# A change to a kernel

A Trainium2 kernel in Tile. Each change is traced through the code before it is run; then its result is given, and at the end why.

## The inputs

From the reference program:

~~~python
D_MODEL = 1024
BATCH = 1
SEQ = 256
DEPTH = 1
PLE_DIM = 256
D_FF = 2816
MLA_HEADS = 8
MLA_NOPE = 64
MLA_ROPE = 32
MLA_QK = MLA_NOPE + MLA_ROPE
MLA_V = 64
MLA_Q_RANK = 256
MLA_KV_RANK = 128
ROPE_THETA = 10000.0
DIFF_HEADS = 4
DIFF_QK = 64
DIFF_V = 2 * DIFF_QK
MIX_WIDTH = MLA_HEADS * MLA_V + DIFF_HEADS * DIFF_V
IN_SIZES = (MLA_Q_RANK, MLA_KV_RANK, MLA_ROPE,
            DIFF_HEADS * 2 * DIFF_QK, DIFF_HEADS * 2 * DIFF_QK, DIFF_HEADS * DIFF_V)
N_IN = sum(IN_SIZES)
IN_OFFSETS = [int(v) for v in np.cumsum(IN_SIZES)[:-1]]
Q_BLOCK = 128
EPS = 1e-6
DEPTH_2 = 2
N_EVEN = (DEPTH_2 + 1) // 2
N_ODD = DEPTH_2 // 2
HG_HEADS = 4
HG_DK = 128
HG_DV = 128
HG_WIDTH = HG_HEADS * HG_DK
HG_CHUNK = 32
CV_CH = D_MODEL - HG_HEADS * HG_DV
CV_K = 31
IN_COLS = 4 * HG_WIDTH + 2 * CV_CH
POOL_WINDOWS = (2, 4, 8, 16)
POOL_GROUPS = len(POOL_WINDOWS)
POOL_CH = D_MODEL // POOL_GROUPS
MEM_LEN = 256
XA_HEADS = 4
XA_DH = D_MODEL // XA_HEADS
LN_EPS = 1e-5
RMS_EPS = 1e-6
def setup_inputs(seed=0):
    out = dict(first_inputs(seed))
    for name, value in second_inputs(seed + 1).items():
        if name != "x":
            out[name + "_2"] = value
    return out
def setup_inputs(seed=0):
    import zlib
    import numpy as np
    out = dict(_drawn_inputs(seed))
    spreads = {}
    factors = {'g_ffn1': 5.415,
     'g_mix': 3.133,
     'g_q_lat': 8.0,
     'g_kv_lat': 8.0,
     'g_mla_q': 8.0,
     'g_mla_k': 8.0,
     'g_diff_q': 6.005,
     'g_diff_k': 6.309,
     'g_diff_sub': 5.774,
     'g_ffn2': 7.943,
     'g_ple_in': 8.0,
     'b_ple_gate': 8.0,
     'g_ple_out': 6.263,
     'lb_param_2': 6.795,
     'mem_ln_g_2': 8.0,
     'mem_ln_b_2': 5.492,
     'hg_norm_g_2': 8.0,
     'cv_b_2': 64.0,
     'cv_ln_g_2': 64.0,
     'cv_ln_b_2': 64.0,
     'pool_scale_2': 8.0}
    for name, (base, spread) in spreads.items():
        noise = np.random.default_rng([zlib.crc32(name.encode()), seed]).standard_normal(out[name].shape)
        drawn = base * np.exp(spread * noise) if base else spread * noise
        out[name] = __import__('jax').numpy.asarray(drawn.astype(out[name].dtype))
    for name, factor in factors.items():
        out[name] = (out[name] * factor).astype(out[name].dtype)
    return out
~~~

## The kernel

This version passes the check below. Parts that the changes do not touch are left out, as marked.

~~~python
import math
from collections import deque
import numpy as np
import concourse.bass as bass
import concourse.tile as tile
from concourse import mybir
F32 = mybir.dt.float32
F32R = mybir.dt.float32r
U32 = mybir.dt.uint32
AF = mybir.ActivationFunctionType
ALU = mybir.AluOpType
AX = mybir.AxisListType
P = 128
T = 256
D = 1024
NB = D // P
DFF = 2816
NF = DFF // P
RMS_EPS = 1e-6
LN_EPS = 1e-5
ALPHA = 4.0 ** 0.25
LAM_INIT = 0.2
LOOK_HI = 3
# ... lines 24 to 30 stand in the diff
    return np.asarray(a).reshape(-1, P).T
def rows(a):
    v = np.asarray(a).reshape(1, -1)
    return np.broadcast_to(v, (P, v.shape[1]))
# ... lines 35 to 57 left out
VEC_COLS = dict(g_ffn1=8, g_mix=8, g_ffn2=8, g_ple_in=8, b_ple_gate=8, g_ple_out=8, g_q_lat=2,
                g_kv_lat=1, g_diff_sub=1, hg_norm_g_2=4, cv_b_2=4, cv_ln_g_2=4, cv_ln_b_2=4,
                pool_scale_2=8, mem_ln_g_2=8, mem_ln_b_2=8, ln_mix_g_2=16, ln_mix_b_2=16,
                ln_xa_g_2=16, ln_xa_b_2=16, ln_ffn_g_2=16, ln_ffn_b_2=16, lb_param_2=12,
# ... lines 62 to 71 left out
    same = (i[:, None] // 32) == (i[None, :] // 32)
# ... lines 73 to 86 left out
    bias = np.stack([-(2.0 ** (-8.0 * (h + 1) / 4)) * dist for h in range(4)])
# ... lines 88 to 103 left out
NULL = Null()
class Net:
    def __init__(self, tc=None, aps=None, order=None, dbg=None):
        self.dry = tc is None
        self.order = [] if self.dry else order
        self.packers = {}
        self.pos = 0
        self.prepped = 0
        self.rested = 0
        self.delayed = []
        self.half = {}
        self.loaded = 0
        self.ready = {}
        self.raws = {}
        self.bg = deque()
        self.dbg = dbg
        if self.dry:
            self.nc = self.tc = NULL
            self.aps = {k: NULL for k in ("xT", "pT", "memT", "vec", "const", "bias", "wts", "out")}
            self.pe = self.ve = self.ac = self.po = NULL
        else:
            self.tc, self.nc, self.aps = tc, tc.nc, aps
            self.pe, self.ve, self.ac, self.po = (
                tc.nc.tensor, tc.nc.vector, tc.nc.scalar, tc.nc.gpsimd)
            self.chunks = chunks_of(order)
            self.chunk_of = {}
# ... lines 130 to 137 stand in the diff
        return NULL if self.dry else self.pst.tile([P, w], F32, name=name, tag="st%d" % w, bufs=ST_BUFS[w])
    def ps(self, name):
        return NULL if self.dry else self.pps.tile([P, 512], F32, name=name, tag="ps", bufs=8)
    def vec(self, name, c=0, n=1):
        a = VEC_AT[name] + c
        return self.vt[:, a:a + n]
    def get(self, name, u, width):
        if self.bg:
            try:
                next(self.bg[0])
            except StopIteration:
                self.bg.popleft()
        if self.dry:
            self.order.append((name, u, width))
            return NULL, NULL
        p = self.pos
        assert self.order[p] == (name, u, width), (self.order[p], name, u)
        while self.prepped < min(p + 1 + LOOK_HI, len(self.order)):
            self.prep_hi(self.prepped)
            self.prepped += 1
        while self.rested < min(p + 1 + LOOK_LO, len(self.order)):
            self.prep_lo(self.rested)
            self.rested += 1
        self.pos += 1
        self.tick()
        return self.ready.pop(p)
    def later(self, *fns):
        if self.dry:
            for f in fns:
                f()
# ... lines 168 to 174 stand in the diff
        while self.delayed:
            self.tick()
    def prep_hi(self, i):
        c = self.chunk_of[i]
        while self.loaded < min(c + RAW_BUFS, len(self.chunks)):
            n = self.loaded
            units, at, width = self.chunks[n]
            raw = self.praw.tile([P, 2048], F32, name="raw", tag="raw", bufs=RAW_BUFS)
            src = self.aps["wts"][at:at + P * width].rearrange("(p c) -> p c", p=P)
            self.nc.sync.dma_start(out=raw[:, :width], in_=src)
            self.raws[n] = raw
            self.loaded += 1
        units, _, _ = self.chunks[c]
        off = sum(self.order[j][2] for j in units if j < i)
        w = self.order[i][2]
        raw = self.raws[c][:, off:off + w]
        hi = self.pw.tile([P, 1024], F32R, name="hi", tag="hi", bufs=W_BUFS)
        self.ac.copy(hi[:, :w], raw)
        self.half[i] = (raw, hi)
    def prep_lo(self, i):
        raw, hi = self.half.pop(i)
        w = self.order[i][2]
        lo = self.pw.tile([P, 1024], F32R, name="lo", tag="lo", bufs=W_BUFS)
        self.ve.tensor_tensor(lo[:, :w], raw, hi[:, :w].bitcast(F32), ALU.subtract)
        self.ready[i] = (hi, lo)
    def flush_bg(self):
        while self.bg:
            for _ in self.bg.popleft():
# ... lines 203 to 209 stand in the diff
        seen = set()
        self.packers[name] = lambda inp, u: np.concatenate(
            [src(inp, j, k) for j, k in tiles[8 * u:8 * u + 8]], axis=1)
# ... lines 213 to 231 stand in the diff
    def stream_B(self, name, K, N, kper, src, x, evac, step=None):
        self.packers[name] = lambda inp, u: np.concatenate(
            [src(inp, u * kper + i) for i in range(kper)], axis=1)
        acc = [self.ps("accB"), self.ps("accB")]
        for u in range(K // kper):
            hi, lo = self.get(name, u, kper * N)
            for i in range(kper):
                k = u * kper + i
                xk = x(k) if callable(x) else x[k]
# ... lines 241 to 252 left out
    def split(self, src, gain=None, name="xs"):
        xs = self.Tt(name, F32R)
        self.split_into(xs, src, gain)
        return xs
    def split_later(self, src, name="xs"):
        xs = self.Tt(name, F32R)
        hi = xs[:, :T]
# ... lines 260 to 262 left out
    def split_into(self, xs, src, gain=None):
        hi = xs[:, :T]
# ... lines 265 to 270 left out
    def setup(self):
        nc, po, ve = self.nc, self.po, self.ve
# ... lines 273 to 289 left out
    def stats(self, n, eps, sums):
        return Stats(self, n, eps, sums)
# ... lines 292 to 298 left out
    def debug(self, name, tiles, w=T):
        if self.dbg is not None and not self.dry:
            self.dbg(self, name, tiles, w)
class Stats:
    def __init__(self, net, n, eps, sums):
        self.net, self.n, self.eps, self.sums = net, n, eps, sums
        self.acc = [None, None]
        self.last = [None, None]
        self.k = 0
        self.z = {}
    def add(self, z):
        net = self.net
        sq = net.St("sq")
        net.ac.activation(sq, z, AF.Square)
        self.z[self.k] = z
        for i, v in enumerate((sq, z) if self.sums else (sq,)):
            if self.k == 0:
                self.acc[i] = v
            elif self.k < self.n - 1:
                if self.k == 1:
                    a = net.St("acc%d" % i)
                    net.ve.tensor_tensor(a, self.acc[i], v, ALU.add)
                    self.acc[i] = a
                else:
                    net.ve.tensor_tensor(self.acc[i], self.acc[i], v, ALU.add)
            else:
                self.last[i] = v
        self.k += 1
    def totals(self):
        net = self.net
# ... lines 329 to 340 left out
    def rms(self):
        net = self.net
        tot = self.totals()
        ms = net.st("ms", 2)
        r = net.st("r", 2)
        net.ve.tensor_scalar(ms, tot[:, 0:2], 1.0 / (self.n * P), self.eps, ALU.mult, ALU.add)
        net.po.tensor_tensor(r, ms, net.mhalf[:, :2], ALU.pow)
        return r
    def rms_rows(self, r, *scales):
        net = self.net
        pb = net.ps("pb")
        net.bcast(pb[:, :T], r)
        out = []
        for s in scales:
            rb = net.St("rb")
            net.ac.activation(rb, pb[:, :T], AF.Copy, scale=s)
# ... lines 357 to 362 stand in the diff
        r = net.st("r", 4)
        ve.tensor_scalar(m[:, 0:4], tot[:, 0:4], 1.0 / (self.n * P), None, ALU.mult)
        ve.tensor_tensor(m[:, 4:6], m[:, 2:4], m[:, 2:4], ALU.mult)
        ve.tensor_tensor(m[:, 6:8], m[:, 0:2], m[:, 4:6], ALU.subtract)
# ... lines 367 to 376 stand in the diff
    return w[k * P:(k + 1) * P, j * P:(j + 1) * P]
def row_tiles(nj, K, head=0, korder=None):
    ko = list(korder or range(K))
    t = [(j, k) for k in ko for j in range(head)]
# ... lines 381 to 387 stand in the diff
    for k in range(NB):
        n.nc.sync.dma_start(out=H[k], in_=aps["xT"][:, k * T:(k + 1) * T])
    n.setup()
# ... lines 391 to 406 stand in the diff
                n.later(lambda: ac.activation(s, s, AF.Silu))
                held[j // 2] = s
            else:
# ... lines 410 to 420 stand in the diff
        n.stream_T(tag + "d", row_tiles(NB, NF), lambda inp, j, k: cut(w2(inp, wd), k, j), hd, evac2)
    stat = n.stats(NB, RMS_EPS, False)
    xs = {}
    for k in range(NB):
        xs[k] = enter(k, H[k], stat, "g_ffn1")
    stat2 = n.stats(NB, RMS_EPS, False)
# ... lines 427 to 436 stand in the diff
        h = n.St("h")
        ve.tensor_tensor(h, H[j], o, ALU.add)
        H[j] = h
        x3[j] = enter(j, h, stat3, "g_ffn2")
    n.nc.scalar.preload_act_table_set("silu_and_others")
    n.stream_T("wout", row_tiles(NB, NB, 3, [4, 5, 6, 7, 0, 1, 2, 3]),
               lambda inp, j, k: cut(w2(inp, "w_out"), k, j), yo, evac_out)
    n.debug("h2", [H[k] for k in range(NB)])
    stat4 = n.stats(NB, RMS_EPS, False)
# ... lines 446 to 483 stand in the diff
    return NULL if n.dry else ap.rearrange("p (a b) -> p a b", a=a)
def over(n, ap, b):
    return NULL if n.dry else ap.unsqueeze(2).to_broadcast([P, ap.shape[1], b])
def inv_rms(n, ss, count):
# ... lines 488 to 499 stand in the diff
            c = slice(t * T, (t + 1) * T)
            ve.tensor_tensor_reduce(src[:, c], S[:, c], bias[:, c], 1.0, -3.0e38, ALU.add, ALU.max,
                                    mx[:, t:t + 1])
        ve.tensor_scalar(mx, mx, -1.0, None, ALU.mult)
    E = n.Tt("E")
# ... lines 505 to 511 stand in the diff
def transposed(n, E, name="pt"):
    o = n.ps(name)
    for kb in range(2):
        for t in range(2):
# ... lines 516 to 522 stand in the diff
    for nm in ("rope_q", "rope_k"):
        tab = n.St("rope")
        g = n.vec(nm, 0, 32)
        cs = three(n, n.ct[:, C_CS:C_CS + 128], 2)
        tb = three(n, tab[:, :128], 2)
        if not n.dry:
            po.tensor_tensor(tb[:, :, 0:32], cs[:, :, 0:32], g.unsqueeze(1).to_broadcast([P, 2, 32]), ALU.mult)
            po.tensor_tensor(tb[:, :, 32:48], cs[:, :, 32:48], g[:, 16:32].unsqueeze(1).to_broadcast([P, 2, 16]), ALU.mult)
            po.tensor_tensor(tb[:, :, 48:64], cs[:, :, 48:64], g[:, 0:16].unsqueeze(1).to_broadcast([P, 2, 16]), ALU.mult)
# ... lines 532 to 537 left out
    ac.activation(small[:, 0:2], small[:, 0:2], AF.Exp)
    ve.scalar_tensor_tensor(small[:, 2:3], small[:, 0:1], LAM_INIT, small[:, 1:2], ALU.add, ALU.subtract)
    po.tensor_scalar(small[:, 3:4], n.vec("mla_q"), 96.0 ** -0.5, None, ALU.mult)
    po.tensor_scalar(small[:, 4:5], n.vec("diff_q"), 0.125, None, ALU.mult)
    po.tensor_scalar(small[:, 5:6], n.vec("g_diff_sub"), 1.0 - LAM_INIT, None, ALU.mult)
    bias = []
    for h in range(4):
        b = n.Tt("bias")
        n.nc.gpsimd.dma_start(out=b, in_=n.aps["bias"][h])
# ... lines 547 to 555 stand in the diff
    krot = n.st("krot", 64)
    def evac0(t, o):
        r = rmix()
        for i, (a, b) in enumerate(((0, 256), (256, 384), (384, 416))):
            ac.activation(junk[:, a:b], o[:, a:b], AF.Square, scale=r[:, t:t + 1],
                          accum_out=ss0[:, 2 * i + t:2 * i + t + 1])
# ... lines 562 to 588 left out
    def qk(dst):
        def evac(t, o):
# ... lines 591 to 613 left out
    K = {(t, g): n.Tt("Kn") for t in range(2) for g in range(2)}
    V = {}
    def heads(tl):
        return NULL if n.dry else tl[:, :384].rearrange("p (h d) -> p h d", h=4)
    def nope(dst):
        def evac(t, o):
# ... lines 620 to 650 left out
    def evac_v(dst, scaled):
        def evac(t, o):
            v = n.Tt("v")
            if scaled:
                ac.activation(v, o, AF.Copy, scale=rmix()[:, t:t + 1])
            else:
                ac.copy(v, o)
            dst[t] = v
        return evac
# ... lines 660 to 669 stand in the diff
            o = n.ps("dT")
            for t in range(2):
                pe.transpose(o[:, t * P:(t + 1) * P], src[t][:, h * P:(h + 1) * P], n.ident)
            s = n.St("dT")
            ac.activation(s, o[:, :T], AF.Copy, scale=gain)
            dT[nm, h] = s
    n.stream_B("vd", NB, 512, 2, win(1440, 1952), xm, evac_v(vd, True), step=dtrans)
    mT = {}
    def mtrans(h):
        for nm, src, gain in (("q", Q, small[:96, 3:4]), ("k", K, n.vec("mla_k")[:96])):
            o = n.ps("mT")
            for t in range(2):
                c = (h % 4) * 96
                pe.transpose(o[:96, t * P:(t + 1) * P], src[t, h // 4][:, c:c + 96], n.ident)
            s = n.St("mT")
            ac.activation(s[:96], o[:96, :T], AF.Copy, scale=gain)
            mT[nm, h] = s
    yo = {}
    state = {}
    oD = [n.ps("oD"), n.ps("oD")]
    def diff_s(h):
        parts = []
        for m in range(2):
            S = n.ps("S")
# ... lines 694 to 705 left out
    def pt(h, key):
# ... lines 707 to 720 left out
    def diff_norm():
        for t in range(2):
# ... lines 723 to 727 left out
            u = n.Tt("dn")
            ve.tensor_tensor(three(n, u, 4), three(n, oD[t], 4), over(n, ss, 128), ALU.mult)
            dD[t] = u
    def diff_out(h):
        o = n.ps("oT")
        for t in range(2):
            pe.transpose(o[:, t * P:(t + 1) * P], dD[t][:, h * P:(h + 1) * P], n.ident)
        yo[4 + h] = n.split(o[:, :T], small[:, 5:6], name="yo")
# ... lines 736 to 749 stand in the diff
        for t in range(2):
            n.mm(S[:, t * T:(t + 1) * T], mT["q", h][:96, t * P:(t + 1) * P], mT["k", h][:96, :T])
        state["E", h], state["r", h] = softmax_parts(n, S)
    def mla_o(h):
# ... lines 754 to 761 left out
    def mla_half(g):
        for t in range(2):
            u = mD.setdefault(t, n.Tt("mD"))
            for h in range(4 * g, 4 * g + 4):
                ac.activation(u[:, h * 64:(h + 1) * 64], oM[t][:, h * 64:(h + 1) * 64], AF.Copy,
                              scale=state["r", h][:, t:t + 1])
        for b in (2 * g, 2 * g + 1):
            o = n.ps("oT")
            for t in range(2):
                pe.transpose(o[:, t * P:(t + 1) * P], mD[t][:, b * P:(b + 1) * P], n.ident)
            yo[b] = n.split(o[:, :T], name="yo")
# ... lines 773 to 778 stand in the diff
            diff_out(i - 3)
        if 0 <= i - 3 < 8:
# ... lines 781 to 786 stand in the diff
    out = {}
    def run():
        st = n.stats(NB, LN_EPS, True)
# ... lines 790 to 802 stand in the diff
    ve, ac = n.ve, n.ac
    t = n.St("nt")
    ve.tensor_tensor(t, z, pb[:, :T], ALU.mult)
    ve.tensor_tensor(t, t, pb[:, T:], ALU.add)
    x = xs_dst = None
    if keep is not None and k in keep:
        x = keep[k]
    else:
        x = n.St("x")
        if keep is not None:
            keep[k] = x
    ac.activation(x, t, AF.Identity, scale=n.vec(g, k), bias=n.vec(b, k))
    if xs is not None:
        xs[k] = n.split(x)
class Lazy:
    def __init__(self, n, st, g, b, off=0, keep=None):
        self.n, self.st, self.g, self.b, self.off = n, st, g, b, off
        self.xs, self.keep, self.pb = {}, {}, None
        if keep:
            self.keep.update(keep)
    def __call__(self, k):
        while k not in self.xs:
            self.make(len(self.xs))
        return self.xs[k]
    def start(self):
        if self.pb is None:
            self.pb = self.st.norm()
    def make(self, k):
        self.start()
        n, ve, ac = self.n, self.n.ve, self.n.ac
        t = n.St("nt")
        ve.tensor_tensor(t, self.st.z[k], self.pb[:, :T], ALU.mult)
        ve.tensor_tensor(t, t, self.pb[:, T:], ALU.add)
        x = self.keep.get(k)
        if x is None:
            x = self.keep[k] = n.St("x")
        g, b = n.vec(self.g, self.off + k), n.vec(self.b, self.off + k)
        ac.activation(x, t, AF.Identity, scale=g, bias=b)
        xs = self.xs[k] = n.Tt("xs", F32R)
        ac.activation(xs[:, :T], t, AF.Identity, scale=g, bias=b)
        ve.tensor_tensor(xs[:, T:], x, xs[:, :T].bitcast(F32), ALU.subtract)
def mem_kv(n, l, mx):
    KT, V = {}, {}
    def run():
        n.packers["xk%d" % l] = lambda inp, u: np.concatenate(
            [cut(w2(inp, "xa_wk_2", l), k, u) for k in range(NB)], axis=1)
        for j in range(NB):
            o = n.ps("kT")[:, :T]
            hi, lo = n.get("xk%d" % l, j, 1024)
# ... lines 852 to 859 left out
        for half in range(2):
# ... lines 861 to 864 left out
            acc = [n.ps("vB"), n.ps("vB")]
            for u in range(4):
                hi, lo = n.get(nm, u, 1024)
                for i in range(2):
                    k = 2 * u + i
                    c = slice(512 * i, 512 * i + 512)
                    for t in range(2):
                        xh = mx[k][:, t * P:(t + 1) * P]
                        xl = mx[k][:, T + t * P:T + (t + 1) * P]
                        n.mm(acc[t], xh, hi[:, c], start=(k == 0), stop=False)
                        n.mm(acc[t], xl, hi[:, c], start=False, stop=False)
                        n.mm(acc[t], xh, lo[:, c], start=False, stop=(k == NB - 1))
                if u == 3:
                    for t in range(2):
                        v = V[half, t] = n.Tt("V")
                        n.ac.copy(v, acc[t])
# ... lines 881 to 896 stand in the diff
    lt = n.st("lt", 32)
    ve.tensor_tensor(lt[:, 0:4], lp[:, 0:4], lp[:, 4:8], ALU.max)
    ve.tensor_tensor(lt[:, 0:4], lt[:, 0:4], lp[:, 8:12], ALU.max)
    for i in range(3):
        ve.tensor_tensor(lt[:, 4 + 4 * i:8 + 4 * i], lp[:, 4 * i:4 * i + 4], lt[:, 0:4], ALU.subtract)
    ac.activation(lt[:, 4:16], lt[:, 4:16], AF.Exp)
# ... lines 903 to 924 left out
        ac.activation(k, o, AF.Sigmoid, scale=-1.0)
        ve.tensor_tensor(k, k, OML, ALU.mult)
    n.stream_B("hf", NB, 512, 2, win(512), xs, evac_f)
    up, cv = {}, {}
    cst = n.stats(4, LN_EPS, True)
    held = {}
# ... lines 931 to 953 left out
    tap_gen = taps()
# ... lines 955 to 977 left out
                o = n.ps("rest")
# ... lines 979 to 1046 left out
    def evac_g(j, o):
# ... lines 1048 to 1069 left out
    n.stream_T("hg", row_tiles(4, NB), winT(lambda j: 1536 + P * j), xs, evac_g)
    filler.fill(5)
    yo = {}
    for h in range(4):
        o = n.ps("oT")
        for t in range(2):
            pe.transpose(o[:, t * P:(t + 1) * P], O[t][:, h * P:(h + 1) * P], n.ident)
# ... lines 1077 to 1084 stand in the diff
    def conv_out(k):
        if k in yo:
            return yo[k]
        c = k - 4
        t = n.St("nt")
        ve.tensor_tensor(t, cst.z[c], pb[:, :T], ALU.mult)
        ve.tensor_tensor(t, t, pb[:, T:], ALU.add)
        ac.activation(t, t, AF.Silu, scale=n.vec("cv_ln_g_2", c), bias=n.vec("cv_ln_b_2", c))
# ... lines 1093 to 1106 stand in the diff
        for t in range(2):
# ... lines 1108 to 1114 stand in the diff
        ve.tensor_tensor(three(n, dg, 2), NULL if n.dry else n.ident.unsqueeze(1).to_broadcast([P, 2, P]),
                         over(n, r, P), ALU.mult)
        o = n.ps("pt")
        for kb in range(2):
            for t in range(2):
                n.mm(o[:, kb * T + t * P:kb * T + (t + 1) * P],
                     E[:, t * T + kb * P:t * T + (kb + 1) * P], dg[:, t * P:(t + 1) * P])
        s = st["P", h] = n.Tt("PT")
        ac.copy(s, o)
    def pv(h):
        s = st.pop(("P", h))
        for d in range(2):
            o = n.ps("pv")
            c = (2 * h + d) % 4 * P
            for kb in range(2):
                n.mm(o[:, :T], V[h // 2, kb][:, c:c + P], s[:, kb * T:(kb + 1) * T],
                     start=(kb == 0), stop=(kb == 1))
            yo[2 * h + d] = n.split(o[:, :T], name="yo")
    for i in range(4 + 2):
        if i < 4:
            sc(i)
        if 0 <= i - 1 < 4:
# ... lines 1137 to 1151 stand in the diff
                ve.scalar_tensor_tensor(z, X[j], ALPHA, o, ALU.mult, ALU.add)
# ... lines 1153 to 1202 stand in the diff
                keep[k] = n.St("xp", 272)
                po.memset(keep[k][:, 0:16], 0.0)
            lz = Lazy(n, st, "ln_ffn_g_2", "ln_ffn_b_2", 0,
                      keep={k: keep[k][:, 16:272] for k in range(NB)})
            lz.start()
            xs = (lz, keep)
            X = lz.keep
        else:
            pb = st.norm()
            for k in range(NB):
# ... lines 1213 to 1216 left out
                ac.activation(x, t, AF.Identity, scale=n.vec("ln_ffn_g_2", NB + k),
                              bias=n.vec("ln_ffn_b_2", NB + k))
                n.nc.sync.dma_start(out=n.aps["out"][:, k * T:(k + 1) * T], in_=x)
def pool_mixer(n, X, xs, evac, filler):
    ac, ve, po = n.ac, n.ve, n.po
    lz, pad = xs
    px = {}
    def block(k):
        g = k // 2
        w = 2 << g
        t = n.St("nt")
        ve.tensor_tensor(t, lz.st.z[k], lz.pb[:, :T], ALU.mult)
        ve.tensor_tensor(t, t, lz.pb[:, T:], ALU.add)
        ac.activation(X[k], t, AF.Identity, scale=n.vec(lz.g, k), bias=n.vec(lz.b, k))
        src, s, sh = pad[k], None, 1
        while sh < w:
            d = n.St("ws", 272)
            ve.tensor_tensor(d[:, 2 * sh - 1:272], src[:, 2 * sh - 1:272], src[:, sh - 1:272 - sh], ALU.add)
            src = d
            sh *= 2
        c = C_CNT + 16 * g
        ve.tensor_tensor(src[:, 16:16 + w - 1], src[:, 16:16 + w - 1], n.ct[:, c:c + w - 1], ALU.mult)
        ve.scalar_tensor_tensor(src[:, 16:272], src[:, 16:272], 1.0 / w, X[k], ALU.mult, ALU.subtract)
        px[k] = n.split(src[:, 16:272], name="px")
    def get(k):
        while k not in px:
            block(len(px))
        return px[k]
    for k in range(NB):
        get(k)
        filler.fill(1)
    n.debug("ffn0", [X[k] for k in range(NB)])
    n.stream_T("pool", row_tiles2(), lambda inp, j, k: pool_cut(inp, j, k), get, evac)
def row_tiles2():
    return [(j, 2 * (j // 2) + i) for j in range(NB) for i in range(2)]
def pool_cut(inp, j, k):
    return inp["pool_w_2"][0, j // 2][(k % 2) * P:(k % 2 + 1) * P, (j % 2) * P:(j % 2 + 1) * P]
# ... lines 1254 to 1262 stand in the diff
        units = list(range(i, min(i + 2, len(order))))
        width = sum(order[u][2] for u in units)
        out.append((units, at, width))
        at += P * width
    return out
def plan():
    n = Net()
    whole(n)
    return n.order, n.packers
def pack_inputs(inputs, order, packers):
    inp = {k: np.asarray(v) for k, v in inputs.items()}
    parts = []
    for units, _, _ in chunks_of(order):
        parts.append(np.concatenate([packers[order[u][0]](inp, order[u][1]) for u in units], axis=1).reshape(-1))
    const, bias = shape_constants()
# ... lines 1278 to 1285 left out
def build(tc, aps, order, dbg=None):
    net = Net(tc, aps, order, dbg)
    with tc.tile_pool(name="c", bufs=1) as pc, tc.tile_pool(name="raw", bufs=RAW_BUFS) as praw, \
            tc.tile_pool(name="w", bufs=W_BUFS) as pw, tc.tile_pool(name="T", bufs=T_BUFS) as pT, \
            tc.tile_pool(name="S", bufs=S_BUFS) as pS, tc.tile_pool(name="st", bufs=8) as pst, \
            tc.tile_pool(name="ps", bufs=8, space=bass.MemoryType.PSUM) as pps, tc.manual_schedule():
        net.pc, net.praw, net.pw, net.pT, net.pS, net.pst, net.pps = pc, praw, pw, pT, pS, pst, pps
        whole(net)
    assert net.pos == len(order)
def kernel(**inputs):
    import concourse.bacc as bacc
    from concourse.bass_utils import run_bass_kernel_spmd
    order, packers = plan()
    arrays = pack_inputs(inputs, order, packers)
    nc = bacc.Bacc("TRN2", target_bir_lowering=False, num_devices=1)
    aps = {k: nc.dram_tensor(k, v.shape, mybir.dt.from_np(v.dtype), kind="ExternalInput").ap()
           for k, v in arrays.items()}
    aps["out"] = nc.dram_tensor("out", [P, NB * T], F32, kind="ExternalOutput").ap()
# ... lines 1304 to 1308 left out
~~~

## The check

Each version is built for the chip and then run in the instruction-level simulator with its race detector on. The run must end, and the outputs must be finite and agree with the reference within bounds. A version can fail by a data race, a semaphore race, a deadlock, NaN or inf, wrong values, a read of memory that it has not written, or a refusal by the build. The simulator fills memory that was never written with NaN and refuses most reads of bytes that still belong to an earlier tile. Tile gives a tile its slot at its first write; tiles of one tag take their slots in the order in which the code first writes them, while other ready work may be reordered; a deadlock over slots is found when the kernel is built.

## Change 1, to the kernel above

~~~diff
--- before.py
+++ after.py
@@ -24,7 +24,7 @@
 LOOK_LO = 2
 RAW_BUFS = 3
 W_BUFS = 5
-T_BUFS = 47
+T_BUFS = 46
 S_BUFS = 38
 ST_BUFS = {2: 48, 4: 12, 6: 4, 8: 12, 32: 6, 64: 2}
 def blocks(a):
@@ -130,8 +130,8 @@
             for c, (units, _, _) in enumerate(self.chunks):
                 for u in units:
                     self.chunk_of[u] = c
-    def Tt(self, name, dt=F32):
-        return NULL if self.dry else self.pT.tile([P, 512], dt, name=name, tag="T", bufs=T_BUFS)
+    def Tt(self, name, dt=F32, w=512):
+        return NULL if self.dry else self.pT.tile([P, w], dt, name=name, tag="T", bufs=T_BUFS)
     def St(self, name, w=T):
         return NULL if self.dry else self.pS.tile([P, w], F32, name=name, tag="S", bufs=S_BUFS)
     def st(self, name, w):
@@ -168,7 +168,7 @@
         else:
             self.delayed.append(list(fns))
     def tick(self):
-        for fns in self.delayed:
+        for fns in list(self.delayed):
             fns.pop(0)()
         self.delayed = [f for f in self.delayed if f]
     def settle(self):
@@ -203,7 +203,7 @@
                 pass
     def mm(self, out, a, b, start=True, stop=True, **k):
         self.pe.matmul(out, a, b, start=start, stop=stop, **k)
-    def stream_T(self, name, tiles, src, x, evac, order=None):
+    def stream_T(self, name, tiles, src, x, evac, w=T):
         left = {}
         for j, k in tiles:
             left[j] = left.get(j, 0) + 1
@@ -213,19 +213,18 @@
         acc = {}
         for t, (j, k) in enumerate(tiles):
             if t % 8 == 0:
-                w = 128 * min(8, len(tiles) - t)
-                hi, lo = self.get(name, t // 8, w)
+                hi, lo = self.get(name, t // 8, P * min(8, len(tiles) - t))
             if j not in acc:
                 acc[j] = self.ps("acc")
             c = 128 * (t % 8)
-            o = acc[j][:, :T]
+            o = acc[j][:, :w]
             xk = x(k) if callable(x) else x[k]
             first, last = j not in seen, left[j] == 1
             seen.add(j)
             left[j] -= 1
-            self.mm(o, hi[:, c:c + P], xk[:, :T], start=first, stop=False)
-            self.mm(o, hi[:, c:c + P], xk[:, T:], start=False, stop=False)
-            self.mm(o, lo[:, c:c + P], xk[:, :T], start=False, stop=last)
+            self.mm(o, hi[:, c:c + P], xk[:, :w], start=first, stop=False)
+            self.mm(o, hi[:, c:c + P], xk[:, w:2 * w], start=False, stop=False)
+            self.mm(o, lo[:, c:c + P], xk[:, :w], start=False, stop=last)
             if last:
                 evac(j, o)
                 del acc[j]
@@ -357,6 +356,8 @@
             out.append(rb)
         return out
     def norm(self):
+        return self.norm_rows(self.norm_cols())
+    def norm_cols(self):
         net, ve = self.net, self.net.ve
         tot = self.totals()
         m = net.st("m", 8)
@@ -367,10 +368,85 @@
         ve.tensor_scalar(m[:, 6:8], m[:, 6:8], 0.0, self.eps, ALU.max, ALU.add)
         net.po.tensor_tensor(r[:, 0:2], m[:, 6:8], net.mhalf[:, :2], ALU.pow)
         ve.scalar_tensor_tensor(r[:, 2:4], m[:, 2:4], -1.0, r[:, 0:2], ALU.mult, ALU.mult)
+        return r
+    def norm_rows(self, r):
+        net = self.net
         pb = net.ps("pb")
         net.bcast(pb[:, :T], r[:, 0:2])
         net.bcast(pb[:, T:], r[:, 2:4])
         return pb
+class Rows:
+    def __init__(self, net, stats, scales=None):
+        self.net, self.stats, self.scales = net, stats, scales
+        self.ready, self.pending = False, []
+        net.later(lambda: None, self.columns, self.rows)
+    def columns(self):
+        self.r = self.stats.rms() if self.scales else self.stats.norm_cols()
+    def rows(self):
+        net = self.net
+        if self.scales:
+            self.rb = self.stats.rms_rows(self.r, *self.scales)
+        else:
+            pb = self.stats.norm_rows(self.r)
+            both = net.Tt("rows")
+            net.ac.copy(both, pb)
+            self.rb = (both[:, :T], both[:, T:])
+        self.ready = True
+        for i, f in enumerate(self.pending):
+            if i == 0:
+                f()
+            else:
+                net.later(*([lambda: None] * (i - 1) + [f]))
+    def when(self, f):
+        if self.ready:
+            f()
+        else:
+            self.pending.append(f)
+    def after(self, f):
+        return lambda *a: self.when(lambda: f(*a))
+class Norm:
+    W = T + 2
+    def __init__(self, net, name, off=0):
+        self.net, self.g, self.b, self.off = net, name + "_g_2", name + "_b_2", off
+        self.stats = Stats(net, NB, LN_EPS, True)
+        self.xs, self.keep = {}, {}
+    def add(self, k, z):
+        n, ve, ac, po = self.net, self.net.ve, self.net.ac, self.net.po
+        W = self.W
+        g, b = n.vec(self.g, self.off + k), n.vec(self.b, self.off + k)
+        xs = self.xs[k] = n.Tt("xs", F32R, 2 * W)
+        for i, v in enumerate((g, b)):
+            c = T + i
+            po.tensor_copy(xs[:, c:c + 1], v)
+            po.tensor_tensor(xs[:, W + c:W + c + 1], v, xs[:, c:c + 1].bitcast(F32), ALU.subtract)
+        ac.activation(xs[:, :T], z, AF.Copy, scale=g)
+        ve.scalar_tensor_tensor(xs[:, W:W + T], z, g, xs[:, :T].bitcast(F32), ALU.mult, ALU.subtract)
+        self.stats.add(z)
+        if k == NB - 1:
+            self.rows = Rows(n, self.stats)
+    def apply(self, o, name):
+        n, ve = self.net, self.net.ve
+        R, NM = self.rows.rb
+        t = n.St(name)
+        c = n.st("c", 2)
+        n.ac.copy(c, o[:, T:T + 2])
+        ve.tensor_tensor(t, o[:, :T], R, ALU.mult)
+        ve.scalar_tensor_tensor(t, NM, c[:, 0:1], t, ALU.mult, ALU.add)
+        return t, c[:, 1:2]
+    def values(self):
+        n, ve, ac = self.net, self.net.ve, self.net.ac
+        for k in range(NB):
+            while not self.rows.ready:
+                yield
+            R, NM = self.rows.rb
+            x = n.St("x")
+            z = self.stats.z[k]
+            ve.tensor_tensor(x, z, R, ALU.mult)
+            ve.tensor_tensor(x, x, NM, ALU.add)
+            ac.activation(x, x, AF.Identity, scale=n.vec(self.g, self.off + k),
+                          bias=n.vec(self.b, self.off + k))
+            self.keep[k] = x
+            yield
 def w2(inp, name, l=0):
     return inp[name][l]
 def cut(w, k, j):
@@ -381,7 +457,7 @@
     return t + [(j, k) for j in range(head, nj) for k in ko]
 def glu_tiles(nj, K, head):
     return row_tiles(2 * nj, K, head)
-def first_block(n):
+def first_block(n, filler):
     ac, ve, po, pe = n.ac, n.ve, n.po, n.pe
     aps = n.aps
     H = [n.St("h") for _ in range(NB)]
@@ -391,16 +467,14 @@
     def enter(k, h, stat, gain):
         stat.add(h)
         return n.split(h, n.vec(gain, k))
-    def ffn(tag, H, xs, stat, wg, wu, wd, after):
+    def ffn(tag, H, xs, stat, wg, wu, wd, after, between=None):
         names = (wg, wu)
         tiles = glu_tiles(NF, NB, 0)
         hd = {}
         held = {}
-        rbs = []
+        rows = Rows(n, stat, (1.0, 0.5))
         def evac(j, o):
-            if not rbs:
-                rbs.extend(stat.rms_rows(stat.rms(), 1.0, 0.5))
-            rb = rbs[0]
+            rb = rows.rb[0]
             if j % 2 == 0:
                 s = n.St("s")
                 ve.tensor_tensor(s, o, rb, ALU.mult)
@@ -410,11 +484,14 @@
                 s = held.pop(j // 2)
                 ve.tensor_tensor(s, s, o, ALU.mult)
                 hd[j // 2] = n.split_later(s, name="hd")
-        n.stream_T(tag + "gu", tiles, lambda inp, j, k: cut(w2(inp, names[j % 2]), k, j // 2), xs, evac)
+        n.stream_T(tag + "gu", tiles, lambda inp, j, k: cut(w2(inp, names[j % 2]), k, j // 2), xs,
+                   rows.after(evac))
+        if between is not None:
+            between()
         n.settle()
         def evac2(j, o):
             h = n.St("h")
-            ve.tensor_tensor(h, o, rbs[1], ALU.mult)
+            ve.tensor_tensor(h, o, rows.rb[1], ALU.mult)
             ve.tensor_tensor(h, h, H[j], ALU.add)
             H[j] = h
             after(j, h)
@@ -427,10 +504,22 @@
     xm = {}
     def after1(k, h):
         xm[k] = enter(k, h, stat2, "g_mix")
+    px = {}
+    def ple_input():
+        for _ in range(30):
+            yield
+        for k in range(2):
+            pt = n.St("pt")
+            n.nc.gpsimd.dma_start(out=pt, in_=aps["pT"][:, k * T:(k + 1) * T])
+            yield
+            px[k] = n.split(pt, name="px")
+            yield
+    n.bg.append(ple_input())
     n.nc.scalar.preload_act_table_set("silu_and_others")
     ffn("f1", H, xs, stat, "w_ffn1_gate", "w_ffn1_up", "w_ffn1_down", after1)
     n.debug("h1", [H[k] for k in range(NB)])
-    yo = mixer(n, xm, stat2)
+    n.flush_bg()
+    yo = mixer(n, xm, stat2, filler)
     stat3 = n.stats(NB, RMS_EPS, False)
     x3 = {}
     def evac_out(j, o):
@@ -446,38 +535,41 @@
     x4 = {}
     def after2(k, h):
         x4[k] = enter(k, h, stat4, "g_ple_in")
-    ffn("f2", H, x3, stat3, "w_ffn2_gate", "w_ffn2_up", "w_ffn2_down", after2)
-    n.debug("h3", [H[k] for k in range(NB)])
-    pt = [n.St("pt") for _ in range(2)]
-    px = {}
-    for k in range(2):
-        n.nc.gpsimd.dma_start(out=pt[k], in_=aps["pT"][:, k * T:(k + 1) * T])
-        px[k] = n.split(pt[k], name="px")
     pstat = n.stats(NB, RMS_EPS, False)
     pp = {}
     def evac_p(j, o):
-        s = n.St("pp")
-        ac.copy(s, o)
-        pstat.add(s)
-        pp[j] = s
-    n.stream_T("pproj", row_tiles(NB, 2), lambda inp, j, k: cut(w2(inp, "w_ple_proj"), k, j), px, evac_p)
+        pp[j] = n.St("pp")
+        ac.copy(pp[j], o)
+        pstat.add(pp[j])
+    def ple_norm(prow):
+        while not prow.ready:
+            yield
+        for j in range(NB):
+            ve.scalar_tensor_tensor(pp[j], pp[j], n.vec("g_ple_out", j), prow.rb[0], ALU.mult, ALU.mult)
+            yield
+    def ple_proj():
+        n.stream_T("pproj", row_tiles(NB, 2), lambda inp, j, k: cut(w2(inp, "w_ple_proj"), k, j), px, evac_p)
+        n.bg.append(ple_norm(Rows(n, pstat, (1.0,))))
+    ffn("f2", H, x3, stat3, "w_ffn2_gate", "w_ffn2_up", "w_ffn2_down", after2, ple_proj)
+    n.debug("h3", [H[k] for k in range(NB)])
+    n.flush_bg()
     x5 = {}
-    rows5 = []
+    row4 = Rows(n, stat4, (1.0,))
     def evac_g(j, o):
-        if not rows5:
-            rows5.extend(stat4.rms_rows(stat4.rms(), 1.0))
-            rows5.extend(pstat.rms_rows(pstat.rms(), 1.0))
-        ve.scalar_tensor_tensor(pp[j], pp[j], n.vec("g_ple_out", j), rows5[1], ALU.mult, ALU.mult)
         s = n.St("gate")
-        ve.tensor_tensor(s, o, rows5[0], ALU.mult)
+        ve.tensor_tensor(s, o, row4.rb[0], ALU.mult)
         ac.activation(s, s, AF.Sigmoid, bias=n.vec("b_ple_gate", j))
-        ve.tensor_tensor(s, s, pp[j], ALU.mult)
-        h = n.St("h")
-        ve.tensor_tensor(h, H[j], s, ALU.add)
-        H[j] = h
-        x5[j] = n.split(h)
+        def rest():
+            ve.tensor_tensor(s, s, pp[j], ALU.mult)
+            H[j] = h = n.St("h")
+            ve.tensor_tensor(h, s, HP[j], ALU.add)
+            x5[j] = n.split(h)
+        n.later(rest)
+    HP = list(H)
     n.nc.scalar.preload_act_table_set("sigmoid_and_others")
-    n.stream_T("pgate", row_tiles(NB, NB), lambda inp, j, k: cut(w2(inp, "w_ple_gate"), k, j), x4, evac_g)
+    n.stream_T("pgate", row_tiles(NB, NB), lambda inp, j, k: cut(w2(inp, "w_ple_gate"), k, j), x4,
+               row4.after(evac_g))
+    n.settle()
     n.debug("h4", [H[k] for k in range(NB)])
     return H, x5
 def three(n, ap, a):
@@ -488,12 +580,14 @@
     w = ss.shape[1] if not n.dry else 0
     n.ve.tensor_scalar(ss, ss, 1.0 / count, RMS_EPS, ALU.mult, ALU.add)
     n.po.tensor_tensor(ss, ss, n.mhalf[:, :w], ALU.pow)
-def softmax_parts(n, S, bias=None):
+def softmax_parts(n, S, bias=None, scale=1.0):
     ve, ac = n.ve, n.ac
     mx = n.st("mx", 2)
     src = S
     if bias is None:
         ve.tensor_reduce(mx, three(n, S, 2), AX.X, ALU.max, negate=True)
+        if scale != 1.0:
+            ve.tensor_scalar(mx, mx, scale, None, ALU.mult)
     else:
         src = n.Tt("sb")
         for t in range(2):
@@ -505,7 +599,8 @@
     sm = n.st("sm", 2)
     for t in range(2):
         c = slice(t * T, (t + 1) * T)
-        ac.activation(E[:, c], src[:, c], AF.Exp, bias=mx[:, t:t + 1], accum_out=sm[:, t:t + 1])
+        ac.activation(E[:, c], src[:, c], AF.Exp, bias=mx[:, t:t + 1], scale=scale,
+                      accum_out=sm[:, t:t + 1])
     rc = n.st("rc", 2)
     ve.reciprocal(rc, sm)
     return E, rc
@@ -516,7 +611,7 @@
             n.pe.transpose(o[:, kb * T + t * P:kb * T + (t + 1) * P],
                            E[:, t * T + kb * P:t * T + (kb + 1) * P], n.ident)
     return o
-def mixer(n, xm, stat):
+def mixer(n, xm, stat, filler):
     ac, ve, po, pe = n.ac, n.ve, n.po, n.pe
     n.nc.scalar.preload_act_table_set("natural_log_exp_and_others")
     ropes = []
@@ -547,9 +642,8 @@
         bias.append(b)
     rm = []
     def rmix():
-        if not rm:
-            rm.append(stat.rms())
-        return rm[0]
+        return NULL if n.dry else rm[0]
+    n.later(lambda: None, lambda: rm.append(stat.rms()))
     lat = {}
     ss0 = n.st("ss0", 6)
     junk = n.Tt("junk")
@@ -660,10 +754,13 @@
     def up(name, heads_, size, a, b):
         return lambda inp, k: np.ascontiguousarray(
             w2(inp, name)[k * P:(k + 1) * P].reshape(P, heads_, size)[:, :, a:b]).reshape(P, -1)
+    filler.fill(1)
     n.stream_B("qup", 2, 512, 2, up("w_q_up", 8, 96, 0, 64), lx, nope(Q))
     n.stream_B("qrp", 2, 256, 2, up("w_q_up", 8, 96, 64, 96), lx, rope)
+    filler.fill(1)
     n.stream_B("kup", 1, 512, 1, up("w_kv_up", 8, 128, 0, 64), lambda k: lx[2], nope(K))
     n.stream_B("vup", 1, 512, 1, up("w_kv_up", 8, 128, 64, 128), lambda k: lx[2], evac_v(V, False))
+    filler.fill(1)
     dT = {}
     def dtrans(h):
         for nm, src, gain in (("q", qd, small[:, 4:5]), ("k", kd, n.vec("diff_k"))):
@@ -736,14 +833,16 @@
     for i in range(7):
         if i < 4:
             diff_s(i)
-        if 0 <= i - 1 < 4:
-            mtrans(2 * (i - 1))
-            mtrans(2 * (i - 1) + 1)
+        if i >= 5:
+            mtrans(i - 5)
         if 0 <= i - 2 < 4:
             pt(i - 2, None)
+        if i < 5:
+            filler.fill(1)
         if 0 <= i - 3 < 4:
             diff_o(i - 3)
     diff_norm()
+    filler.fill(1)
     oM = {}
     def mla_s(h):
         S = n.ps("S")
@@ -773,6 +872,8 @@
     for i in range(8 + 3):
         if i < 8:
             mla_s(i)
+        if i + 2 < 8:
+            mtrans(i + 2)
         if 0 <= i - 2 < 8:
             pt(i - 2, None)
         if 3 <= i < 7:
@@ -781,6 +882,8 @@
             mla_o(i - 3)
         if i - 3 == 4:
             mla_half(0)
+        if i in (1, 4, 7, 9):
+            filler.fill(1)
     mla_half(1)
     return yo
 def mem_norm(n):
@@ -790,13 +893,17 @@
         for k in range(NB):
             m = n.St("mem")
             n.nc.gpsimd.dma_start(out=m, in_=n.aps["memT"][:, k * T:(k + 1) * T])
+            yield
             st.add(m)
             yield
+        r = st.norm_cols()
         yield
-        pb = st.norm()
+        yield
+        pb = st.norm_rows(r)
         yield
         for k in range(NB):
             norm_block(n, pb, st.z[k], "mem_ln_g_2", "mem_ln_b_2", k, out, None)
+            yield
             yield
     return out, run()
 def norm_block(n, pb, z, g, b, k, xs, keep):
@@ -881,16 +988,23 @@
                 yield
     return KT, V, run()
 class Filler:
-    def __init__(self, gen):
-        self.gen = gen
-    def fill(self, c=10 ** 6):
+    def __init__(self, *gens):
+        self.gens = list(gens)
+        self.at = 0
+    def step(self):
+        while self.at < len(self.gens):
+            try:
+                next(self.gens[self.at])
+                return True
+            except StopIteration:
+                self.at += 1
+        return False
+    def fill(self, c):
         for _ in range(c):
-            if self.gen is None:
-                return
-            try:
-                next(self.gen)
-            except StopIteration:
-                self.gen = None
+            self.step()
+    def through(self, i):
+        while self.at <= i and self.step():
+            pass
 def hybrid(n, H, xs, filler):
     ac, ve, po, pe = n.ac, n.ve, n.po, n.pe
     lp = n.vec("lb_param_2", 0, 12)
@@ -1077,8 +1191,6 @@
         y = n.St("y")
         ve.scalar_tensor_tensor(y, o[:, :T], n.vec("hg_norm_g_2", h), sg[h], ALU.mult, ALU.mult)
         yo[h] = n.split(y, name="yo")
-    while n.bg and n.bg[0] is tap_gen and filler.gen is not None and len(cv) < 4:
-        filler.fill(1)
     n.flush_bg()
     pb = cst.norm()
     filler.fill(2)
@@ -1093,14 +1205,17 @@
         yo[k] = n.split(t, name="yo")
         return yo[k]
     return conv_out
-def cross(n, l, lz, KT, V, filler):
+def cross(n, l, ln, KT, V):
     ac, ve, po, pe = n.ac, n.ve, n.po, n.pe
     qT = {}
     def evac_q(j, o):
-        qT[j] = n.St("qT")
-        ac.activation(qT[j], o, AF.Copy, scale=1.0 / 16)
-    n.stream_T("xq%d" % l, row_tiles(NB, NB, 3), lambda inp, j, k: cut(w2(inp, "xa_wq_2", l), k, j),
-               lz, evac_q)
+        t, c = ln.apply(o, "qT")
+        n.later(lambda: ac.activation(t, t, AF.Identity, bias=c))
+        qT[j] = t
+    n.stream_T("xq%d" % l, row_tiles(NB, NB), lambda inp, j, k: cut(w2(inp, "xa_wq_2", l), k, j),
+               ln.xs, ln.rows.after(evac_q), Norm.W)
+    n.settle()
+    values = ln.values()
     st, yo = {}, {}
     def sc(h):
         S = n.ps("S")
@@ -1108,7 +1223,7 @@
             for b in range(2):
                 n.mm(S[:, t * T:(t + 1) * T], qT[2 * h + b][:, t * P:(t + 1) * P], KT[2 * h + b],
                      start=(b == 0), stop=(b == 1))
-        st["E", h] = softmax_parts(n, S)
+        st["E", h] = softmax_parts(n, S, scale=1.0 / 16)
     def pt(h):
         E, r = st.pop(("E", h))
         dg = n.St("dgr")
@@ -1137,15 +1252,14 @@
             pt(i - 1)
         if 0 <= i - 2 < 4:
             pv(i - 2)
+        for _ in range(2):
+            next(values, None)
+    for _ in values:
+        pass
     return yo
-def second_block(n, H, xs, memx):
+def second_block(n, H, xs, KT, V, filler):
     ac, ve, po, pe = n.ac, n.ve, n.po, n.pe
-    KT, V = {}, {}
-    fl = {}
-    for l in range(2):
-        KT[l], V[l], g = mem_kv(n, l, memx)
-        fl[l] = Filler(g)
-    def residual(X, stat, scale=None):
+    def residual(X, norm, scale=None):
         def evac(j, o):
             z = n.St("z")
             if scale is None:
@@ -1153,50 +1267,46 @@
             else:
                 ac.activation(z, o, AF.Copy, scale=n.vec(scale, j))
                 ve.scalar_tensor_tensor(z, X[j], ALPHA, z, ALU.mult, ALU.add)
-            stat.add(z)
+            norm(j, z)
         return evac
     X = {k: H[k] for k in range(NB)}
     for l in range(2):
-        st = n.stats(NB, LN_EPS, True)
+        ln = Norm(n, "ln_mix", l * NB)
         if l == 0:
-            yo = hybrid(n, X, xs, fl[0])
-            fl[0].fill(2)
+            yo = hybrid(n, X, xs, filler)
             n.stream_T("abo", row_tiles(NB, NB, 3), lambda inp, j, k: cut(w2(inp, "ab_w_out_2"), k, j),
-                       yo, residual(X, st))
+                       yo, residual(X, ln.add))
         else:
-            pool_mixer(n, X, xs, residual(X, st, "pool_scale_2"), fl[1])
-        lz = Lazy(n, st, "ln_mix_g_2", "ln_mix_b_2", l * NB)
-        lz.start()
-        fl[l].fill()
-        yo = cross(n, l, lz, KT[l], V[l], None)
-        X = lz.keep
+            pool_mixer(n, X, xs, residual(X, ln.add, "pool_scale_2"), filler)
+        filler.through(1 + l)
+        yo = cross(n, l, ln, KT[l], V[l])
+        X = ln.keep
         n.debug("mix%d" % l, [X[k] for k in range(NB)])
-        st = n.stats(NB, LN_EPS, True)
         n.nc.scalar.preload_act_table_set("silu_and_others")
+        ln = Norm(n, "ln_xa", l * NB)
         n.stream_T("xo%d" % l, row_tiles(NB, NB), lambda inp, j, k, l=l: cut(w2(inp, "xa_wo_2", l), k, j),
-                   yo, residual(X, st))
-        lz = Lazy(n, st, "ln_xa_g_2", "ln_xa_b_2", l * NB)
-        lz.start()
-        if l == 0:
-            fl[1].fill(3)
+                   yo, residual(X, ln.add))
         hd, held = {}, {}
         def evac(j, o):
+            t, c = ln.apply(o, "s")
             if j % 2 == 0:
-                s = held[j // 2] = n.St("s")
-                ac.activation(s, o, AF.Silu)
+                held[j // 2] = t
+                n.later(lambda: ac.activation(t, t, AF.Silu, bias=c))
             else:
                 s = held.pop(j // 2)
-                ve.tensor_tensor(s, s, o, ALU.mult)
+                ve.scalar_tensor_tensor(s, t, c, s, ALU.add, ALU.mult)
                 hd[j // 2] = n.split_later(s, name="hd")
-        n.stream_T("g%d" % l, row_tiles(2 * NF, NB, 4),
+        n.bg.append(ln.values())
+        n.stream_T("g%d" % l, row_tiles(2 * NF, NB),
                    lambda inp, j, k, l=l: cut(w2(inp, ("ffn_wg_2", "ffn_wu_2")[j % 2], l), k, j // 2),
-                   lz, evac)
+                   ln.xs, ln.rows.after(evac), Norm.W)
         n.settle()
-        X = lz.keep
+        n.flush_bg()
+        X = ln.keep
         n.debug("xa%d" % l, [X[k] for k in range(NB)])
         st = n.stats(NB, LN_EPS, True)
         n.stream_T("d%d" % l, row_tiles(NB, NF), lambda inp, j, k, l=l: cut(w2(inp, "ffn_wd_2", l), k, j),
-                   hd, residual(X, st))
+                   hd, residual(X, lambda j, z: st.add(z)))
         if l == 0:
             keep = {}
             for k in range(NB):
@@ -1254,9 +1364,12 @@
 def whole(n):
     memx, gen = mem_norm(n)
     n.bg.append(gen)
-    H, xs = first_block(n)
-    n.flush_bg()
-    second_block(n, H, xs, memx)
+    KT, V, gens = {}, {}, {}
+    for l in range(2):
+        KT[l], V[l], gens[l] = mem_kv(n, l, memx)
+    filler = Filler(gens[0], gens[1])
+    H, xs = first_block(n, filler)
+    second_block(n, H, xs, KT, V, filler)
 def chunks_of(order):
     out, at = [], 0
     for i in range(0, len(order), 2):
~~~

### Trace

1. Hunks in order.
 - `T_BUFS` 47 to 46. `Tt` gains `w`.
 - `tick` iterates over a copy of `delayed`.
 - `stream_T` takes a width `w`, reading `acc[:, :w]`, `xk[:, :w]` and `xk[:, w:2*w]`.
 - `norm` is split into `norm_cols` and `norm_rows`.
 - New `Rows` (deferred statistics) and `Norm` (tag "T" tiles of 516 columns, tags "st2" and "S").
 - `ffn` uses `Rows` and `between`. `ple_input` and `ple_norm` go onto `bg`. The gate's tail is delayed.
 - `softmax_parts` gains `scale`. `rmix` is computed in a tick. Fillers enter the mixer, and `mtrans` moves.
 - `mem_norm` gains yields. `Filler` takes two generators. The tap loop in `hybrid` goes.
 - `cross` and `second_block` use `Norm`. `whole` builds both `mem_kv` generators early.

2. Space for tag "T". The largest tile is now 2 * 258 = 516 words, 2064 bytes. 46 * 2064 = 94944 bytes, against 47 * 2048 = 96256. Rounding each slot to 2080 gives 95680, still less. Closed.

3. Does `tick` lose or repeat an entry when `rows` calls `later`? The copy fixes the set being popped. Additions go to `self.delayed`, and the filter `[f for f in self.delayed if f]` keeps them. Each added list has at least one function, since `i - 1` is 0 or more. Closed.

4. `Rows` by hand in "f1gu", eight tiles per j. Get 0 ticks the empty lambda, and j=0 goes to `pending`. Get 1 runs `columns`, and j=1 is pending. Get 2 runs `rows`: evac(0) runs and appends silu 0, then `later([f1])`. After get 2's tiles, evac(2) runs directly. Get 3 pops silu 0, then f1, then silu 2. f1 pops `held[0]` after its Silu. The order 0, 2, 1 is harmless because `held` is keyed by `j // 2`. Middle and last trips run directly, with Silu one tick before the odd evac. `n.settle()` finishes the split tails.

5. Can the pending evacs exhaust PSUM? At get 2, acc0, acc1 and the totals or `pb` tile are live, then acc2. That is about four of eight banks, or six with a parked `vB` pair. Closed.

6. Dry plan against the real build: `later` runs at once when dry, so `ready` is true. `pending` is set before the `later` call. No evac, bg generator or delayed function printed calls `get`. Filler steps are at fixed counts, and `through` only exhausts. The order is the same in both.

7. Can a readiness loop spin forever in `flush_bg`? `ple_norm` waits on `prow.ready`; `between()` precedes `n.settle()`, which drains `columns` and `rows`, and `flush_bg` comes after. `ln.values()` on bg also follows `n.settle()`. In `cross`, `values` is first stepped after `settle`. Closed.

8. `Norm.add` bytes. `xs[:, :256]` comes from ScalarE and 256 and 257 from `po.tensor_copy`. `xs[:, 258:514]` comes from VectorE, and 514 and 515 from `po.tensor_tensor` with c = 256, 257 and W = 258. The matmul reads 0:258 and 258:516, all written. GpSimd touches SBUF only. N = 258 is under 512, so each output stays in one bank; the Trainium skill's PSUM page limits a matmul output to one bank.

9. Algebra: column 256 gives W'g and column 257 gives W'b. `apply` forms o*R + NM*c0 and returns c1 as bias. That equals W'((z*R + NM)*g + b), matching `values`. Each VectorE instruction reads at most one PSUM tensor, `o[:, :T]`. The two extra columns are copied to SBUF first, so the scalars are legal.

10. Is `k == NB - 1` always the last add? `abo` with head 3 finishes 0, 1, 2 and then 3 to 7. `xo` and `pool` ascend. `rows` exists before `ln.rows.after`. `stats.z[k]` matches because adds ascend.

11. Attention scale: `mx` is the negated max, multiplied by 1/16. Exp takes scale 1/16 with that bias. It equals the former scaling of q. The q bias is applied by `later` and settled before `sc`.

12. `rmix` reads `rm[0]`, appended at the second tick. The stream call that uses `evac0` is left out. `evac0` takes o of 416 columns over eight K blocks. A weight tile of 1024 columns holds two such blocks, so at least four gets precede the evac. The append is earlier. Closed as far as printed.

13. Memory chain: `mem_kv` reads `mx`; `n.flush_bg()` before `mixer` completes `mem_norm` and `ple_input`. So `memx` and `px` exist before the first `filler.fill(1)` and `pproj`.

14. `mtrans` order: 0 and 1 run at i = 5, 6. In the second loop `mla_s(i)` uses head i and then `mtrans(i + 2)` makes 2 to 7. Each head is made before use. At most three heads, six "S" tiles, are live instead of sixteen.

15. Filler count in the mixer: 3 + 5 + 1 + 4 = 13. If each `xk` unit yields once, eight steps make KT, four make V half 0, and the 13th opens a `vB` pair, parked until `hybrid`. The diff loop holds oD (2) and no `vB`; the mla loop holds oM (2) and `vB` (2), and S, mT, oT are evacuated in turn. `wout` adds three accumulators: five. f2 reaches about six.

16. "S" in f2: H 8, KT 8, pp 8, rb 2, prow 1, held and stats about 5: near 32 of 38. `through(1 + l)` at l = 0 is `through(1)`, so both generators finish early. Is that too many tiles? In cross 0: z 8, KT 16, qT 8, dgr 1, x one ahead of z: about 34. z and qT free as `values` and `sc` proceed. It fits.

17. "T": f2 holds x3 8, hd 22, memx 8, px 2, V 2 = 42 of 46. Mixer near `vup`: px 2, memx 8, xm 8, Q 4, K 4, V 2, qd and kd 4, bias 4, lx 1 = 37, plus left-out temporaries. Layer 0 FFN: xs 8, hd 22, rows 1, V[1] 4 = 35. The hybrid's middle is left out, so its total cannot be formed.

18. Gate: `HP = list(H)` is taken before the stream; `rest` binds its own s and j. `pp` is scaled by `flush_bg` beforehand. `n.settle()` ends it before H is returned. Residuals in `second_block` take X before `ln` is rebound, and `values` are complete before `xo` or `d` reads `X[j]`. Closed.

19. Weighing: no printed line yields a fault. The riskiest new access is the 258-wide read of `xs`, closed by the four writes in `Norm.add`. The remaining risk is slot pressure on "T", "S" and PSUM in the left-out mixer and hybrid lines, which would show as a deadlock at build. The forecast is a pass.

Verdict before the run: it passes the check (chance of passing: 74 in 100).

### Result

The version passed the check.

## Why change 1 passed

A near version deadlocked:

~~~text
DeadlockException: Deadlock detected!
Tile mT_3632 (needed by I-3633, InstActivation from kernel.py::784) is waiting for a slot of tag 'S' of pool 'S' (bufs=38); all of that tag's slots are held by KT_3080, KT_3159, KT_3340, KT_3427, KT_3519, KT_3613, acc0_2886, h_1874, h_1965, h_2056, h_2142, h_2234, h_2324, h_2416, h_2502, mT_3379, mT_3384, mT_3389, mT_3394, mT_3466, mT_3471, mT_3476, mT_3481, mT_3558, mT_3563, mT_3568, mT_3573, mT_3622, mT_3627, pp_2871, pp_2882, pp_2895, pp_2907, pp_2925, pp_2937, pp_2949, pp_2961, sq_2963.
[cut]
~~~

From that version to this one:

~~~diff
--- before.py
+++ after.py
@@ -468,5 +468,5 @@
         stat.add(h)
         return n.split(h, n.vec(gain, k))
-    def ffn(tag, H, xs, stat, wg, wu, wd, after):
+    def ffn(tag, H, xs, stat, wg, wu, wd, after, between=None):
         names = (wg, wu)
         tiles = glu_tiles(NF, NB, 0)
@@ -487,4 +487,6 @@
         n.stream_T(tag + "gu", tiles, lambda inp, j, k: cut(w2(inp, names[j % 2]), k, j // 2), xs,
                    rows.after(evac))
+        if between is not None:
+            between()
         n.settle()
         def evac2(j, o):
@@ -518,24 +520,5 @@
     n.debug("h1", [H[k] for k in range(NB)])
     n.flush_bg()
-    pstat = n.stats(NB, RMS_EPS, False)
-    pp = {}
-    def evac_p(j, o):
-        pp[j] = n.St("pp")
-        ac.copy(pp[j], o)
-        pstat.add(pp[j])
-    def ple_proj():
-        n.stream_T("pproj", row_tiles(NB, 2), lambda inp, j, k: cut(w2(inp, "w_ple_proj"), k, j), px, evac_p)
-        yield
-    filler.gens.insert(0, ple_proj())
     yo = mixer(n, xm, stat2, filler)
-    filler.through(0)
-    prow = Rows(n, pstat, (1.0,))
-    def ple_norm():
-        while not prow.ready:
-            yield
-        for j in range(NB):
-            ve.scalar_tensor_tensor(pp[j], pp[j], n.vec("g_ple_out", j), prow.rb[0], ALU.mult, ALU.mult)
-            yield
-    n.bg.append(ple_norm())
     stat3 = n.stats(NB, RMS_EPS, False)
     x3 = {}
@@ -553,5 +536,20 @@
     def after2(k, h):
         x4[k] = enter(k, h, stat4, "g_ple_in")
-    ffn("f2", H, x3, stat3, "w_ffn2_gate", "w_ffn2_up", "w_ffn2_down", after2)
+    pstat = n.stats(NB, RMS_EPS, False)
+    pp = {}
+    def evac_p(j, o):
+        pp[j] = n.St("pp")
+        ac.copy(pp[j], o)
+        pstat.add(pp[j])
+    def ple_norm(prow):
+        while not prow.ready:
+            yield
+        for j in range(NB):
+            ve.scalar_tensor_tensor(pp[j], pp[j], n.vec("g_ple_out", j), prow.rb[0], ALU.mult, ALU.mult)
+            yield
+    def ple_proj():
+        n.stream_T("pproj", row_tiles(NB, 2), lambda inp, j, k: cut(w2(inp, "w_ple_proj"), k, j), px, evac_p)
+        n.bg.append(ple_norm(Rows(n, pstat, (1.0,))))
+    ffn("f2", H, x3, stat3, "w_ffn2_gate", "w_ffn2_up", "w_ffn2_down", after2, ple_proj)
     n.debug("h3", [H[k] for k in range(NB)])
     n.flush_bg()
@@ -836,7 +834,6 @@
         if i < 4:
             diff_s(i)
-        if 0 <= i - 1 < 4:
-            mtrans(2 * (i - 1))
-            mtrans(2 * (i - 1) + 1)
+        if i >= 5:
+            mtrans(i - 5)
         if 0 <= i - 2 < 4:
             pt(i - 2, None)
@@ -876,4 +873,6 @@
         if i < 8:
             mla_s(i)
+        if i + 2 < 8:
+            mtrans(i + 2)
         if 0 <= i - 2 < 8:
             pt(i - 2, None)
~~~

The riskiest place is tag "S" during the mixer, where 38 slots serve H, KT, mT and any long-lived `pp`. The near version held all 38: 8 `h`, 6 `KT`, 8 `pp`, 1 `acc0`, 1 `sq` and 14 `mT`. Those 14 are seven heads' q and k tiles, and `mT_3632` was the fifteenth.

Two orderings caused that. `ple_proj` ran as the first filler generator inside the mixer, so `pp` and the unfinished `pstat` tiles stayed live until readers placed after the mixer. `mtrans(2 * (i - 1))` and its partner built all eight heads before `mla_s(0)`, the first reader of any `mT`. The code therefore puts the releasing matmul after the write that needs a slot.

Here `between()` calls `ple_proj` only after the "f2gu" stream, which removes the ten PLE tiles from the mixer. `if i >= 5: mtrans(i - 5)` and `mtrans(i + 2)` after `mla_s(i)` keep at most three heads, six `mT` tiles, live. At the loop position that failed, none is yet made. The deciding rule comes from the message, the stated slot behaviour and `tc.manual_schedule()` in `build`: a first write needs a free slot of its tag, and where each engine's order is fixed, a release that lies behind it on its engine, or behind work that waits for it, cannot help. Either reordering alone was not run.

On a chip. No chip run of this version is shown, and a pass in the simulator leaves that open.

The trace in hindsight. The forecast was right. Steps 14 and 16 decided it: head order with six against sixteen `mT` tiles, and `pp` counted in f2 rather than in the mixer. Step 15 assumed one yield per `xk` unit; the near message supports it, since six `KT` tiles match seven filler steps less one spent on `ple_proj`. Step 17 left the hybrid's "T" total open, and steps 12 and 15 leaned on left-out lines; the pass settles that slots suffice at build. Step 16 never summed "S" in the mixer itself, the place where the near version jammed.

To carry over. When filler work or early transposes are moved into a phase with a full slot pool, list every tile of that tag held at the peak and check that some holder's last reader precedes the next first write. Work whose results are read only after the phase adds to the whole peak.
